# A change to a kernel

A Trainium2 kernel in raw Bass. Each change is traced through the code before it is run; then its result is given, and at the end why.

## The inputs

From the reference program:

~~~python
D_MODEL = 1024
BATCH = 1
SEQ = 256
DEPTH = 2
DEEPNORM_ALPHA = (2 * DEPTH) ** 0.25
DEEPNORM_BETA = (8 * DEPTH) ** -0.25
LN_EPS = 1e-5
RMS_EPS = 1e-6
NUM_BUCKETS = 32
REL_MAX_DIST = 2048
REL_HEADS = 4
GDN_HEADS = 6
GDN_DK = 128
GDN_DV = 128
GDN_CONV = 4
GDN_CHUNK = 64
GDN_QK = GDN_HEADS * GDN_DK
GDN_V = GDN_HEADS * GDN_DV
SWA_CONFIGS = ((128, 1), (512, 4), (2048, 16))
SWA_GROUPS = len(SWA_CONFIGS)
SWA_HEADS = 4
SWA_HEAD_DIM = 64
SWA_BLOCK = 128
SWA_QKV = SWA_GROUPS * SWA_HEADS * SWA_HEAD_DIM
SWA_OUT = SWA_HEADS * SWA_HEAD_DIM
DIFF_HEADS = 4
DIFF_HEAD_DIM = 64
DIFF_QK = DIFF_HEADS * 2 * DIFF_HEAD_DIM
DIFF_V = DIFF_HEADS * 2 * DIFF_HEAD_DIM
Q_BLOCK = 128
GLA_HEADS = 4
GLA_DK = 64
GLA_DV = 128
GLA_GATE_RANK = 16
GLA_GATE_TAU = 16.0
GLA_CHUNK = 64
GLA_QK = GLA_HEADS * GLA_DK
GLA_V = GLA_HEADS * GLA_DV
D_FF = 2816
FFN_CONV = 3
EVEN_SIZES = (GDN_QK, GDN_QK, GDN_V, GDN_V, GDN_HEADS, GDN_HEADS, SWA_QKV, SWA_QKV, SWA_QKV)
N_MIXERS = 2
def setup_inputs(seed=0):
    out = dict(first_inputs(seed))
    for name, value in second_inputs(seed + 1).items():
        if name != "x":
            out[name + "_2"] = value
    return out
def setup_inputs(seed=0):
    import zlib
    import numpy as np
    out = dict(_drawn_inputs(seed))
    spreads = {}
    factors = {'gdn_norm_w': 3.852,
     'diff_lambda': 3.701,
     'diff_norm_w': 2.851,
     'gla_b_gate': 3.303,
     'gla_norm_w': 3.129,
     'ffn_conv_b': 2.767,
     'ret_gn_g_2': 8.0,
     'router_b_2': 4.097}
    for name, (base, spread) in spreads.items():
        noise = np.random.default_rng([zlib.crc32(name.encode()), seed]).standard_normal(out[name].shape)
        drawn = base * np.exp(spread * noise) if base else spread * noise
        out[name] = jnp.asarray(drawn.astype(out[name].dtype))
    for name, factor in factors.items():
        out[name] = (out[name] * factor).astype(out[name].dtype)
    return out
~~~

## The kernel

This version passes the check below. Parts that the changes do not touch are left out, as marked.

~~~python
import math
from contextlib import ExitStack
import numpy as np
import concourse.bass as bass
from concourse import mybir
F32 = mybir.dt.float32
F32R = mybir.dt.float32r
I32 = mybir.dt.int32
ALU = mybir.AluOpType
ACT = mybir.ActivationFunctionType
X = mybir.AxisListType.X
ALPHA = 4 ** 0.25
LAM0 = 0.8 - 0.6 * math.exp(-0.3)
LQ = math.log(128 ** -0.5)
SLOTS = 3
# ... lines 16 to 36 left out
    def did(self, *key):
        self.n += 1
        if key:
            self.at[key] = self.n
        return 1
# ... lines 42 to 47 left out
    def wait_ge(self, sem, v):
        if self.seen.get(id(sem), 0) < v:
            self.seen[id(sem)] = v
            self.e.wait_ge(sem, v)
# ... lines 52 to 83 left out
    def take(self, key, ring):
        n = self.turn.get(ring, 0)
        self.turn[ring] = n + 1
        b = ring[n % len(ring)]
        self.of[key], before, self.last[b] = b, self.last.get(b), key
        return self.aps[b], before
# ... lines 90 to 97 left out
def weave(units, steps, width, fill=0):
    left, live, at, out, k = list(range(units)), [], {}, [], 0
    while left or live:
        while left and len(live) < width:
            u = left.pop(0)
            live.append(u)
            at[u] = 0
        for u in list(live):
            out.append((u, at[u]))
            at[u] += 1
            if at[u] == steps:
                live.remove(u)
        if k < fill:
            out.append((None, k))
            k += 1
    return out + [(None, j) for j in range(k, fill)]
ADA = 13
R8 = tuple(range(8))
# ... lines 116 to 120 left out
SWA = weave(8, 4, 3, 12)
L2 = [(None, 0)] + [(u, k if u is not None else k + 1) for u, k in weave(6, 2, 3, 5)]
GDN = [(u, 0) for u in range(4)] + [(None, 0), (None, 1)] \
    + [(u, k + 1 if u is not None else k + 2) for u, k in weave(4, 16, 4, 4 + ADA)]
# ... lines 125 to 131 stand in the diff
def chunks(kind, *srcs):
    return [(src, kind, c) for src in srcs for c in range(4)]
# ... lines 134 to 140 stand in the diff
def moe_loads(l, lo, hi):
    return [(w, l, p) for q in range(lo, hi) for w in ("mg", "mu", "md") for p in PAIR[q]]
def all_loads():
# ... lines 144 to 147 left out
    out += ffn(0)
    ada = [("ada", 2 + k // 6, k % 6) for k in range(12)]
# ... lines 150 to 156 stand in the diff
LOADS = all_loads()
EXTRA = [(5, 6, 7, 3, 4), (6, 7, 4, 5, 3)]
ABOVE = [(5, 6, 7), (6, 7)]
def all_slots():
    out, used, last, turn, seen, narrow = {}, {}, {}, 0, [0, 0], 0
    for name in LOADS:
        if name[0] in NARROW:
# ... lines 164 to 167 left out
            continue
# ... lines 169 to 179 left out
PLACE = all_slots()
# ... lines 181 to 237 left out
def emit(nc, ctx, ins, out):
    _, kat, _ = consts()
# ... lines 240 to 242 left out
    def sb(name, cols, dt=F32):
        return ctx.enter_context(nc.sbuf_tensor(name, [128, cols], dt))
    def sem(name):
        return ctx.enter_context(nc.semaphore(name))
    masks = kat["m1"][0]
    with ExitStack() as st:
        def over(name, *dims, dt=F32R):
            return st.enter_context(nc.sbuf_tensor(name, [128, *dims], dt))
# ... lines 251 to 256 left out
    with ExitStack() as st:
        st.enter_context(nc.sbuf_tensor("below_xTs", [128, ncon + 2048], F32))
        xth = st.enter_context(nc.sbuf_tensor("xth", [128, 8, 256], F32R))
# ... lines 260 to 265 left out
    ring = sb("ring", SLOTS * 4096)
# ... lines 267 to 273 left out
    gate = sb("gate", 1024)
# ... lines 275 to 278 left out
    psum = ctx.enter_context(nc.psum_tensor("ps", [128, 8, 512], F32))
    scratch = nc.dram_tensor("scratch", [4, 384], F32)
    s_pe, s_dve, s_act, s_pool = sem("pe_done"), sem("dve_done"), sem("act_done"), sem("pool_done")
    s_x = [sem(f"x{h}_landed") for h in range(2)]
    s_par = sem("params_landed")
    s_ring = [sem(f"ring{i}_landed") for i in range(WIDE)]
# ... lines 285 to 289 left out
    ps = Banks([psum[:, i, :] for i in range(8)], (v, a))
# ... lines 291 to 296 left out
    def R(name):
# ... lines 298 to 318 left out
    def chunk(n, i):
        src, kind, c = CHUNKS[n][i]
# ... lines 321 to 323 left out
    def half_arrived(name, h):
        n, count, _ = PLACE[name]
        return s_half[2 * n + h], 16 * count
    def arrived(name):
        n, count, _ = PLACE[name]
# ... lines 329 to 333 left out
    class Arena:
        def __init__(self, stack, n, cols):
            self.ap, self.top, self.cols = stack.enter_context(nc.sbuf_tensor(f"arena{n}", [128, cols], F32)), 0, cols
        def take(self, cols):
            self.top += cols
            assert self.top <= self.cols, (self.top, self.cols)
            return self.ap[:, self.top - cols:self.top]
    def fr(stack, name, *dims):
        return stack.enter_context(nc.sbuf_tensor(name, [128, *dims], F32R))
    class Mem:
        pass
    E, F, O, B, M, Q = Mem(), [Mem(), Mem()], Mem(), Mem(), [Mem(), Mem()], Mem()
    def rows(ap, n, w):
        return ap.rearrange("p (n m) -> p n m", n=n)
    with ExitStack() as st:
# ... lines 349 to 351 left out
        E.oT = rows(m.take(2048), 8, 256)
        top = m.top
# ... lines 354 to 357 left out
        m.top = top
# ... lines 359 to 361 left out
        m.top = here
        E.u = [{k: m.take(384) for k in ("a", "b", "DT", "EG", "LT", "QK", "E", "D", "kbe", "vb")} for _ in range(4)]
        m.top = 23000
# ... lines 365 to 373 left out
    with ExitStack() as st:
# ... lines 375 to 382 left out
        O.oT = rows(O.oTf, 8, 256)
# ... lines 384 to 387 left out
        O.sS = [m.take(512) for _ in range(4)]
        O.sP = [m.take(256) for _ in range(4)]
        O.two = [m.take(512), O.sS[0]]
        O.qs = [m.take(512) for _ in range(2)]
        O.ks = [m.take(512) for _ in range(2)]
        O.ee = [m.take(512) for _ in range(2)]
        O.acc = [m.take(512) for _ in range(2)]
        O.mt = [m.take(512) for _ in range(2)]
        O.qd, O.kdT, O.kdt, O.Sg = (rows(m.take(256), 2, 128) for _ in range(4))
    with ExitStack() as st:
        B.olo = fr(st, "oTlo", 8, 256)
        m = Arena(st, 4, 5014 + 2 * 4096 - 2048)
        B.gk = m.take(1024)
        B.xT = rows(m.ap[:, m.top:m.top + 2048], 8, 256)
        B.vs = m.take(2048).rearrange("p (t n) -> p t n", t=2)
        B.qk = rows(m.take(4096), 16, 256)
        B.az = [m.take(384) for _ in range(5)]
        B.sp = [m.take(384) for _ in range(5)]
    for l in range(2):
        with ExitStack() as st:
            m = Arena(st, 5 + 2 * l, 3470)
            M[l].eids = st.enter_context(nc.sbuf_tensor(f"eids{l}", [128, 8], I32))
            M[l].qs, M[l].rk, M[l].co, M[l].col = (m.take(n) for n in (96, 32, 48, 42))
            M[l].spt, M[l].rem = m.take(96), m.take(16)
            M[l].xg = rows(m.take(2048), 8, 256)
            M[l].gk = m.take(1024)
            M[l].hTf, M[l].hd = M[l].gk[:, 0:512], M[l].gk[:, 512:1024]
            M[l].hT = rows(M[l].hTf, 4, 128)
            M[l].yh, M[l].pm = fr(st, f"yhi{l}", 1024), fr(st, f"seats{l}", 2, 256)
# ... lines 417 to 420 left out
            M[l].ringx = st.enter_context(nc.sbuf_tensor(f"ringx{l}", [128, (WIDE - SLOTS) * 4096], F32))
            M[l].xh, M[l].xl = ([ap[:, h, :] for h in range(2)] for ap in (xhi, xlo))
    with ExitStack() as st:
        Q.glo, Q.ghi = (fr(st, f"gated{i}", 16, 256) for i in range(2))
    with ExitStack() as st:
        m = Arena(st, 6, 5014 + 3 * 4096)
        Q.gT = rows(m.take(4096), 16, 256)
        Q.qk = rows(m.take(4096), 16, 256)
        Q.xT = rows(m.ap[:, m.top:m.top + 2048], 8, 256)
        Q.vr = m.take(4096).rearrange("p (t n) -> p t n", t=2)
        Q.dec = kc[:, masks:masks + 2048]
        Q.cs = m.take(512)
        Q.tmpr = [m.take(512) for _ in range(3)]
        Q.rtmp = [m.take(384) for _ in range(3)]
        Q.gk = xTs[:, 0:1024]
        Q.otmp = [m.take(512) for _ in range(3)]
        Q.raw = Q.tmpr + Q.otmp
# ... lines 438 to 459 left out
    def tensor():
        def bank(*key, ring=R8):
            ap, before = ps.take(key, ring)
            if before is not None:
                t.wait_ge(*ps.emptied(before))
            return ap
# ... lines 466 to 486 left out
        def first_tiles(n, src, tag, xT=xT):
# ... lines 488 to 502 left out
            banks = [bank(tag, c) for c in range(2)]
# ... lines 504 to 534 left out
        def down_part(banks, src, lhs, rows_):
            view = slot(src, 4)
            t.wait_ge(*arrived(src))
            for k in rows_:
                for h in range(2):
                    for c in range(2):
                        r = mm(banks[2 * h + c], lhs[:, k, h * 128:h * 128 + 128], view[:, k, c * 512:c * 512 + 512],
                               k == 0, False)
# ... lines 543 to 552 stand in the diff
                for q, (w, xx) in enumerate(((hi, xth), (hi, xtl), (lo, xth))):
                    r = mm(b[:, 0:256], w[:, k, :], xx[:, k, :], k == 0 and q == 0, k == 7 and q == 2)
            r.then_inc(s_pe, t.did(tag, j))
# ... lines 556 to 564 stand in the diff
                for h in range(2):
                    tk = slice(h * 128, h * 128 + 128)
                    for k in range(2):
                        for q, (w, xx) in enumerate(((hi, xth), (lo, xth), (hi, xtl))):
                            r = mm(banks[h], xx[:, 2 * c + k, tk], w[:, k, :], c + k + q == 0, (c, k, q) == (3, 1, 2))
                    if c == 3 and h == 0:
                        r.then_inc(s_pe, t.did(tag, h))
                r.then_inc(s_pe, t.did(*((tag, h) if c == 3 else ())))
                t.note("part", n, i + c)
            t.note("used", src)
        def down_split(n, tag, i0, high, low, ready, among={}):
            banks = [bank(tag, i) for i in range(4)]
            total = len(CHUNKS[n]) - i0
            order = [(f, h) for f in range(total - 4) for h in range(2)] \
                + [(f, h) for h in range(2) for f in range(total - 4, total)]
            for f, h in order:
                if h == 0 and f in among:
                    among[f]()
                _, hi, lo = chunk(n, i0 + f)
                t.wait_ge(*v("split", n, i0 + f))
                t.wait_ge(*ready(f))
                tk = slice(h * 128, h * 128 + 128)
                for c in range(2):
                    cc = slice(c * 512, c * 512 + 512)
                    for q, (x_, w) in enumerate(((high(f), hi), (high(f), lo), (low(f), hi))):
                        r = mm(banks[2 * h + c], x_[:, tk], w[:, 0, cc], f == 0 and q == 0, f == total - 1 and q == 2)
                if f == total - 1:
                    r.then_inc(s_pe, t.did(*tag, "half", h))
                elif h == 1:
                    r.then_inc(s_pe, t.did())
                if h == 1:
                    t.note("part", n, i0 + f)
                    if f % 4 == 3:
                        t.note("used", CHUNKS[n][i0 + f][0])
# ... lines 599 to 602 left out
        def down(srcs, tag, lhs, banks=None):
            total = 4 * len(srcs)
            begun = banks is not None
            banks = banks or [bank(tag, i) for i in range(4)]
# ... lines 607 to 621 left out
        def ada_piece(s, k):
# ... lines 623 to 633 left out
            if k:
                i, j = 2 * s + (k - 1) // 6, (k - 1) % 6
                t.wait_ge(*a("adr", i, j))
                b = bank("ada", i, j)
# ... lines 638 to 648 stand in the diff
        def three(key, l, r, more=None):
            b = bank(*key)
            for i in range(3):
                k = mm(b[:, i * 128:i * 128 + 128], l(i), r(i), True, more is None)
                if more is not None:
# ... lines 654 to 665 left out
        def even():
# ... lines 667 to 690 left out
            for u, k in SWA:
# ... lines 692 to 695 left out
                base, nk, nt = (h % 2) * 64, 128 * (th + 1), 3 * (th + 1)
# ... lines 697 to 742 left out
            banks = [bank(("dn", 0), i) for i in range(4)]
# ... lines 744 to 763 left out
            for h in range(2):
# ... lines 765 to 767 left out
                r.then_inc(s_pe, t.did("dn", 0, "half", h))
# ... lines 769 to 819 left out
        def ffn(l):
# ... lines 821 to 832 left out
            banks = [bank("dn", n, i) for i in range(4)]
# ... lines 834 to 848 left out
        def odd():
# ... lines 850 to 869 left out
            for u, k in DIFF:
                if u is None:
# ... lines 872 to 879 left out
                    if k == 12:
# ... lines 881 to 883 left out
                        for h in range(4):
                            base = (h % 2) * 64
# ... lines 886 to 888 left out
                    kind, j = AMONG[k]
# ... lines 890 to 926 left out
            for h in range(4):
                base = (h % 2) * 64
# ... lines 929 to 933 left out
            banks = [bank(("dn", 2), i) for i in range(4)]
# ... lines 935 to 944 left out
        def gla_level(i):
# ... lines 946 to 959 left out
                               qv[64 * aa:64 * aa + 64, seg * 128:seg * 128 + 128], True, True)
                    r.then_inc(s_pe, t.did("gl", i, th, aa))
# ... lines 962 to 980 stand in the diff
                    zb = ps("sbz", u)
                    t.wait_ge(*g("sbs", u))
                    mm(zb[:, 0:256], K("ntri"), B.sp[m][:, 0:256], False, False)
# ... lines 984 to 994 stand in the diff
            down_split(4, ("dn", 4), 20, lambda f: xth[:, f, :], lambda f: B.olo[:, f, :], lambda f: v("sbo", 2 * f + 1))
            t.note("pre", 4)
        def moe(l):
            n, m = 5 + 2 * l, M[l]
            x_transposed(n)
            o = pat["rw"][0]
# ... lines 1001 to 1140 left out
        def ret():
# ... lines 1142 to 1149 left out
            for u, k in RETU:
                if u is None:
                    kind, j = GATES[k]
# ... lines 1153 to 1160 left out
                if k == 0:
# ... lines 1162 to 1164 left out
                    mm(b[:, 256:384], Q.qk[:, 8 + u, 128:256], Q.qk[:, u, 128:256], True, True).then_inc(s_pe, t.did("rs", u))
# ... lines 1166 to 1191 left out
    def vector():
# ... lines 1193 to 1195 left out
        def ts(o, i, s1, s2, op0, op1=None):
            v.own()
            return v.tensor_scalar(o, i, s1, s2, op0, op1)
# ... lines 1199 to 1201 left out
        def copy(o, i):
            v.own()
            return v.tensor_copy(o, i)
# ... lines 1205 to 1210 left out
        def x_transposed(n, cols=None, split=None, xT=xT):
            for h in range(2):
                for kp in range(2):
# ... lines 1214 to 1229 left out
                    if split is not None:
                        hi, lo = (ap[:, 4 * kp:4 * kp + 4, h * 128:h * 128 + 128] for ap in split)
                        v.wait_ge(*a("xhi", n, h, kp))
                        tt(lo, dst, hi.bitcast(F32), ALU.subtract).then_inc(s_dve, v.did("xsp", n))
        def norm(n, src, gated, last=False):
            st = small[:, 600:624]
            v.note("pre", n)
            for h in range(2):
                v.wait_ge(*t("dn", n, "half", h))
                for c in range(2):
                    xx = x[:, h, c * 512:c * 512 + 512]
                    b = src(2 * h + c)
                    if gated:
                        d = tmpn[:, c * 512:c * 512 + 512]
                        tt(d, b, gate[:, c * 512:c * 512 + 512], ALU.mult).then_inc(s_dve, v.did("free", *key_of(n, 2 * h + c)))
# ... lines 1245 to 1254 left out
                ts(st[:, 4 * h + 2:4 * h + 3], mv[:, 1:2], 1e-5, None, ALU.add).then_inc(s_dve, v.did("var", n, h))
# ... lines 1256 to 1268 left out
        def ada_piece(s, k):
# ... lines 1270 to 1276 left out
            if j == 5:
                sh, sc = mods[:, 24 * i:24 * i + 8], mods[:, 24 * i + 8:24 * i + 16]
                o = 8 * (3 + i)
# ... lines 1280 to 1289 stand in the diff
        def evac_rows(tag, h, dst):
            v.wait_ge(*t(tag, h))
            copy(dst, ps(tag, h)[:, 0:dst.shape[1]]).then_inc(s_dve, v.did("free", tag, h))
            v.note(tag, h)
        def even():
# ... lines 1295 to 1298 left out
            for n in range(12):
# ... lines 1300 to 1307 left out
                if n < 6 or n % 2:
                    v.wait_ge(*t("qb", n))
                    src = ps("qb", n)[:, 0:256]
                    if n < 6:
                        ts(E.qbk[:, n, :], src, 0.125, None, ALU.mult).then_inc(s_dve, v.did("free", "qb", n))
# ... lines 1313 to 1323 left out
            ts(small[:, 24:36], small[:, 24:36], 1.0, None, ALU.add).then_inc(s_dve, v.did())
# ... lines 1325 to 1336 left out
            ts(small[:, 84:96], small[:, 48:60], -1.0, None, ALU.mult).then_inc(s_dve, v.did())
# ... lines 1338 to 1379 left out
            norm(0, lambda i: ps(("dn", 0), i), False)
# ... lines 1381 to 1393 left out
        def swa(u, k):
# ... lines 1395 to 1408 left out
            elif k == 1:
                v.wait_ge(*a("sw_exp", u))
                recip(sm[:, 2:3], sm[:, 1:2]).then_inc(s_dve, v.did())
                ts(sS[:, 0:3 * nk], sS[:, 0:3 * nk], sm[:, 2:3], None, ALU.mult).then_inc(s_dve, v.did("sw_p", u))
# ... lines 1413 to 1460 left out
                        tt(m["D"], m["D"], ps("gEA", u, lev)[:, 0:384], ALU.subtract) \
# ... lines 1462 to 1472 left out
        def low_half(n, i):
            if i < len(CHUNKS[n]):
                part, hi, lo = chunk(n, i)
                v.wait_ge(*a("hi", n, i))
                v.tensor_tensor(lo, part, hi.bitcast(F32), ALU.subtract).then_inc(s_dve, v.did("split", n, i))
        def ffn_split(l, i):
# ... lines 1479 to 1484 left out
            if i < 44:
                hi, lo = (w[:, q].rearrange("p (k n) -> p k n", k=8) for q in range(2))
                part = view[:, :, c * 128:c * 128 + 128]
            else:
                hi, lo, part = w[:, 0], w[:, 1], view[:, c, :]
            v.tensor_tensor(lo, part, hi.bitcast(F32), ALU.subtract).then_inc(s_dve, v.did("split", n, i))
# ... lines 1491 to 1498 left out
        def ffn(l):
# ... lines 1500 to 1502 left out
            def split(i):
# ... lines 1504 to 1520 left out
            norm(n, lambda i: ps("dn", n, i), False)
        def odd():
# ... lines 1523 to 1537 left out
            ts(small[:, 205:206], small[:, 204:205], -LAM0, None, ALU.add).then_inc(s_dve, v.did())
            ts(small[:, 206:207], C("dnw"), 1.0 - LAM0, None, ALU.mult).then_inc(s_dve, v.did())
            Bq = O.Bc.rearrange("p (n t m) -> p n t m", n=2, t=2)
            for u, k in DIFF:
# ... lines 1542 to 1565 left out
                kind, j = AMONG[k]
# ... lines 1567 to 1572 left out
            for h in range(4):
                v.wait_ge(*t("glo", h))
                copy(O.oT[:, 4 + h, :], ps("glo", h)[:, 0:256]).then_inc(s_dve, v.did("free", "glo", h))
# ... lines 1576 to 1583 left out
            norm(2, lambda i: ps(("dn", 2), i), False)
        def gates():
# ... lines 1586 to 1597 left out
            ts(O.la, O.la, -1.0 / 16, None, ALU.mult).then_inc(s_dve, v.did())
# ... lines 1599 to 1602 left out
        def diff(u, k):
# ... lines 1604 to 1615 left out
            elif k == 1:
                v.wait_ge(*a("df_exp", u))
                recip(sm[:, 4:6], sm[:, 2:4]).then_inc(s_dve, v.did())
                ts(sm[:, 5:6], sm[:, 5:6], small[:, 205:206], None, ALU.mult).then_inc(s_dve, v.did())
                ts(sS[:, 0:nk], sS[:, 0:nk], sm[:, 4:5], None, ALU.mult).then_inc(s_dve, v.did())
# ... lines 1621 to 1654 left out
                    v.note("glm", i, th)
        def sb_stage():
            stage_begins(3)
# ... lines 1658 to 1675 stand in the diff
                    stt(B.sp[u % 5], ps("sbz", u)[:, 0:384], 0.0, B.az[u % 5], ALU.max, ALU.add).then_inc(s_dve, v.did("sbs", u))
                elif k == 2:
                    base, n = (u % 2) * 64, u // 2
                    v.wait_ge(*t("sbo", u))
                    o, hi = ps("sbo", u)[base:base + 64, 0:256], xth[base:base + 64, n, :]
# ... lines 1681 to 1690 stand in the diff
            stage_begins(n - 1)
            cols = after(n - 1)
# ... lines 1693 to 1726 left out
            ts(sel, sel, 1.0, 1e30, ALU.subtract, ALU.mult).then_inc(s_dve, v.did())
# ... lines 1728 to 1731 left out
            tt(q[:, 80:82], q[:, 78:80], q[:, 76:78], ALU.subtract).then_inc(s_dve, v.did("top", n))
            v.wait_ge(*a("top", n))
            ts(q[:, 82:84], q[:, 80:82], 1.0, None, ALU.add).then_inc(s_dve, v.did())
# ... lines 1735 to 1744 left out
            ts(m.rk, ps("cnt", n)[:, 0:32], 1.0, None, ALU.subtract).then_inc(s_dve, v.did())
            def seats(i):
# ... lines 1747 to 1750 left out
                for weighted in (False, True):
                    for j, pair in enumerate(GROUPS[i]):
                        for e in range(2):
                            p, o = PAIR[pair][e % len(PAIR[pair])], 128 * j + 64 * e
                            for h in range(2):
                                chosen, rank, weight = where(l, p, h)
                                dst, by, key = (m.pw, weight, "pw") if weighted else (m.pm, chosen, "pm")
                                v.tensor_scalar(dst[:, h, o:o + 64], K("iota")[:, 0:64], rank, by, ALU.is_equal, ALU.mult) \
                                    .then_inc(s_dve, v.did(key, n, i))
            def again(j):
                mx = q[:, 90:91]
                ts(ov, m.rem, 64.5, None, ALU.is_gt).then_inc(s_dve, v.did())
                tt(wv, ov, K("e16")[:, 0:16], ALU.mult).then_inc(s_dve, v.did())
                red(mx, wv).then_inc(s_dve, v.did())
                ts(hot, wv, mx, None, ALU.is_equal).then_inc(s_dve, v.did())
# ... lines 1766 to 1773 left out
                ts(mx, mx, -1.0, 16.0, ALU.mult, ALU.add).then_inc(s_dve, v.did())
                ts(mx, mx, 15.0, None, ALU.min).then_inc(s_dve, v.did())
                copy(m.eids[:, j:j + 1], mx).then_inc(s_dve, v.did("eids", n, j))
                if j == 0:
                    red(mx, m.rem).then_inc(s_dve, v.did())
                    ts(mx, mx, 64.5, None, ALU.is_gt).then_inc(s_dve, v.did())
# ... lines 1780 to 1818 left out
            ts(rkx, ps("cnt", n)[:, 0:32], 1.0, None, ALU.subtract).then_inc(s_dve, v.did())
# ... lines 1820 to 1834 left out
        def ret():
# ... lines 1836 to 1846 left out
            ts(ang, ang, K("freq"), None, ALU.mult).then_inc(s_dve, v.did())
            for name, dst, shift in (("sin", Q.cs[:, 256:512], 0.0), ("cos", Q.cs[:, 0:256], 0.25)):
                ts(kq, ang, 1.0 / (2 * math.pi), shift, ALU.mult, ALU.add).then_inc(s_dve, v.did())
# ... lines 1850 to 1854 left out
                if shift:
                    ts(dst, dst, math.pi / 2, None, ALU.add).then_inc(s_dve, v.did())
                ts(dst, dst, math.pi, -math.pi, ALU.min, ALU.max).then_inc(s_dve, v.did(name))
            sinT, cosT = Q.cs[:, 256:512], Q.cs[:, 0:256]
            def rotated(n):
# ... lines 1860 to 1864 left out
                tt(Q.qk[:, n, :], raw, t2, ALU.add).then_inc(s_dve, v.did("rq", n))
            def centered(j):
                for h in range(2):
# ... lines 1868 to 1871 left out
                    ts(mean, mean, 1.0 / 256, None, ALU.mult).then_inc(s_dve, v.did())
# ... lines 1873 to 1882 left out
            def gated(f):
# ... lines 1884 to 1886 left out
                stt(g_, Q.qk[:, u + 8 * d, :], C("rgn", f, f + 1), g_, ALU.mult, ALU.mult).then_inc(s_dve, v.did("gated", f))
# ... lines 1888 to 1893 left out
            for u, k in RETU:
                if u is None:
                    kind, j = GATES[k]
# ... lines 1897 to 1915 left out
                elif k == 2:
                    v.wait_ge(*a("rv", u))
                    for d in range(2):
                        tt(Q.qk[:, u + 8 * d, :], o[:, d * 256:d * 256 + 256], w[:, 0:256], ALU.mult).then_inc(s_dve, v.did("unit", u))
            for f in range(16):
                low_half(6, i + f + 3)
                if 0 < f < 9:
                    gated_low(7 + f)
# ... lines 1924 to 1930 stand in the diff
        odd()
        ffn(1)
# ... lines 1933 to 1937 left out
    def scalar():
# ... lines 1939 to 1941 left out
        def copy(o, i):
            return act(o, i, ACT.Copy)
# ... lines 1944 to 1949 left out
        def x_transposed(n, cols=None, split=None, halves=None, xT=xT):
            for h in range(2):
                if h and halves is not None:
                    act(halves[0], x[:, 0, :], ACT.Copy).then_inc(s_act, a.did("xhi", n, 0))
                for kp in range(2):
# ... lines 1955 to 1968 left out
                    if split is not None:
                        if on_v:
                            a.wait_ge(*v("xT", n, h, kp))
                        copy(split[0][:, 4 * kp:4 * kp + 4, h * 128:h * 128 + 128], dst).then_inc(s_act, a.did("xhi", n, h, kp))
        def high_half(n, i):
            if i < len(CHUNKS[n]):
                part, hi, _ = chunk(n, i)
                src, _, c = CHUNKS[n][i]
                a.wait_ge(*half_arrived(src, c // 2))
                if i >= 4:
                    a.wait_ge(*t("part", n, i - 4))
                a.activation(hi, part, ACT.Copy).then_inc(s_act, a.did("hi", n, i))
        def rms(key, dst, bank, scale, eps, add=None):
# ... lines 1982 to 1987 left out
        def evac_rows(tag, h, dst):
            a.wait_ge(*t(tag, h))
            copy(dst, ps(tag, h)[:, 0:dst.shape[1]]).then_inc(s_act, a.did("free", tag, h))
            a.note(tag, h)
# ... lines 1992 to 1997 left out
        def even():
# ... lines 1999 to 2019 left out
            act(small[:, 120:126], R("alog"), ACT.Exp).then_inc(s_act, a.did("alog_exp"))
# ... lines 2021 to 2023 left out
            for u, k in SWA:
# ... lines 2025 to 2028 left out
                base, nt = (h % 2) * 64, 3 * (th + 1)
# ... lines 2030 to 2102 left out
                copy(m["D"], ps("gD", u)[:, 0:384]).then_inc(s_act, a.did("free", "gD", u))
# ... lines 2104 to 2113 left out
        def ffn(l):
            n, m = 1 + 2 * l, F[l]
            fw, fb = C(f"fw{l}"), C(f"fb{l}")
            def high(i):
# ... lines 2118 to 2128 left out
                a.activation(w, part, ACT.Copy).then_inc(s_act, a.did("hi", n, i))
# ... lines 2130 to 2165 left out
        def odd():
# ... lines 2167 to 2187 left out
            for u, k in DIFF:
                if u is None:
# ... lines 2190 to 2197 left out
                    kind, j = AMONG[k]
# ... lines 2199 to 2228 left out
                elif k == 3:
                    a.wait_ge(*t("dfo", u))
                    copy(O.oT[:, h, th * 128:th * 128 + 128], ps("dfo", u)[:, 0:128]).then_inc(s_act, a.did("free", "dfo", u))
# ... lines 2232 to 2239 left out
        def sb_stage():
            tables("natural_log_exp_and_others")
            stage_begins(3)
# ... lines 2243 to 2260 stand in the diff
                    a.wait_ge(*t("sbz", u))
                    if u >= 5:
                        a.wait_ge(*t("sbo", u - 5))
                    act(az, z, ACT.Abs).then_inc(s_act, a.did())
                    act(az, az, ACT.Exp, scale=-1.0).then_inc(s_act, a.did())
                    act(az, az, ACT.Ln, bias=1.0).then_inc(s_act, a.did("sbl", u))
                else:
# ... lines 2268 to 2275 stand in the diff
            stage_begins(n - 1)
            cols = after(n - 1)
# ... lines 2278 to 2290 left out
            copy(m.gk.rearrange("p (k n) -> p k n", k=8),
                 bc(mods[:, 24 * i + 16:24 * i + 24].rearrange("p (k a) -> p k a", a=1), [128, 8, 128])).then_inc(s_act, a.did("gk", i))
            for c in range(2):
                a.wait_ge(*t("gate", i, c))
                copy(gate[:, 512 * c:512 * c + 512], ps("gate", i, c)).then_inc(s_act, a.did("free", "gate", i, c))
            a.wait_ge(*v("top", n))
            act(q[:, 80:82], q[:, 80:82], ACT.Exp).then_inc(s_act, a.did("top", n))
# ... lines 2298 to 2351 left out
        def ret():
# ... lines 2353 to 2385 left out
            for u, k in RETU:
                if u is None:
                    kind, j = GATES[k]
# ... lines 2389 to 2438 left out
    def gpsimd():
        def load_rows(i):
            g.own()
            for c in range(2):
                g.dma_start(lnp[:, 1024 * c:1024 * c + 1024], ins["rows"][2 * i + c:2 * i + c + 1, :].broadcast_to([128, 1024])) \
# ... lines 2444 to 2448 left out
        def rows_applied(n):
            g.wait_ge(s_row, 32 * n)
            g.wait_ge(*v("xT", n, 1))
            if n in (1, 3):
                g.wait_ge(*v("xsp", n))
            if n in (5, 7):
                g.wait_ge(*a("xhi", n, 1))
# ... lines 2456 to 2466 stand in the diff
        def norm(n):
            g.note("early", n)
            g.note("pre", n)
            for h in range(2):
                st = small[:, 600 + 4 * h:604 + 4 * h]
                g.wait_ge(*v("var", n, h))
                g.tensor_tensor(st[:, 3:4], st[:, 2:3], half[:, 0:1], ALU.pow).then_inc(s_pool, g.did("rstd", n, h))
        def ffn(l):
            n, m = 1 + 2 * l, F[l]
            stage_begins(n - 1)
            rows_applied(n)
# ... lines 2478 to 2487 left out
        def odd():
            stage_begins(1)
            rows_applied(2)
# ... lines 2491 to 2497 left out
                    g.own()
                    g.tensor_tensor(O.acc[th], O.acc[th], O.mt[th], ALU.add).then_inc(s_pool, g.did("gla", i, th))
# ... lines 2500 to 2512 stand in the diff
                    g.wait_ge(*a("sbe", u))
                    keep(B.az[u % 5]).then_inc(s_pool, g.did("sba", u))
            norm(4)
        def plain(n):
            stage_begins(n - 1)
            rows_applied(n)
# ... lines 2519 to 2550 left out
    def sync():
        def load(name, src):
            i, _, old = PLACE[name]
            if name[0] in NARROW:
                for h in range(2):
# ... lines 2556 to 2561 left out
                    s.dma_start(ring[:, i * 4096 + lo:i * 4096 + lo + 2048], src[:, lo:lo + 2048]).then_inc(s_half[2 * i + h], 16)
# ... lines 2563 to 2567 left out
            if i >= SLOTS and (old is None or old[1] != name[1]) and i not in ABOVE[name[1]]:
                s.wait_ge(*(v("sbo", 15) if not name[1] else t("used", ("wro", 3)) if i == 3 else v("unit", 7)))
# ... lines 2570 to 2612 left out
    def _(e):
# ... lines 2614 to 2617 left out
    def _(e):
# ... lines 2619 to 2621 left out
    def _(e):
# ... lines 2623 to 2625 left out
    def _(e):
# ... lines 2627 to 2629 left out
    def _(e):
        s.begin(e)
        sync()
def kernel(**inputs):
# ... lines 2634 to 2638 left out
    def tiles(w, kt, cols):
        n = w.shape[1] // cols
        return w.reshape(kt, 128, n, cols).transpose(2, 1, 0, 3).reshape(n, 128, kt * cols)
# ... lines 2642 to 2650 left out
    ins = {"x": a["x"][0]}
    ins["we"] = tiles(_np.concatenate([we[:, 0:3072], we[:, 3084:4620]], 1), 8, 512)
    ins["wev"] = tiles(we[:, 4620:5132], 8, 512)
    ins["wev2"] = tiles(we[:, 5132:5388], 8, 256)
    ins["woe"] = rowtiles(a["w_out_even"][0], 4)
    ins["woo"] = rowtiles(a["w_out_odd"][0], 4)
    ins["wo"] = tiles(_np.concatenate([wo[:, 0:1024], wo[:, 1536:2048], wo[:, 2560:3072]], 1), 8, 512)
    ins["wov"] = tiles(_np.concatenate([wo[:, 1024:1536], wo[:, 2048:2560]], 1), 8, 512)
    for l in range(2):
        u = a["ffn_w_up"][l].reshape(1024, 2, 11, 256).transpose(0, 2, 1, 3).reshape(1024, 5632)
        ins[f"wu{l}"] = tiles(u, 8, 512)
        d = a["ffn_w_down"][l]
        ins[f"wd{l}"] = rowtiles(d[0:2560], 4)
        ins[f"wdl{l}"] = rowtiles(d[2560:2816], 2)
# ... lines 2665 to 2672 stand in the diff
    ins["wrv"] = tiles(wr[:, 2048:4096], 8, 512)
    ins["wro"] = rowtiles(a["ret_w_out_2"][0], 4)
    ins["mg"] = _np.concatenate([tiles(w, 8, 512) for w in a["moe_w_gate_2"].reshape(32, 1024, 512)])
    ins["mu"] = _np.concatenate([tiles(w, 8, 512) for w in a["moe_w_up_2"].reshape(32, 1024, 512)])
    ins["md"] = _np.concatenate([rowtiles(w, 4) for w in a["moe_w_down_2"].reshape(32, 512, 1024)])
# ... lines 2678 to 2694 left out
    rows = []
# ... lines 2696 to 2710 left out
~~~

## The check

Each version is built for the chip and then run in the instruction-level simulator with its race detector on. The run must end, and the outputs must be finite and agree with the reference within bounds. A version can fail by a data race, a semaphore race, a deadlock, NaN or inf, wrong values, a read of memory that it has not written, or a refusal by the build. The simulator fills memory that was never written with NaN and refuses most reads of bytes that still belong to an earlier tile.

## Change 1, to the kernel above

~~~diff
--- before.py
+++ after.py
@@ -125,7 +125,10 @@
 AMONG = [("po", 12), ("ada", 0), ("po", 13), ("ada", 1), ("po", 14), ("po", 15), ("vd", 0), ("ada", 2), ("vd", 1)] \
     + [("ada", k) for k in range(3, ADA)]
 DIFF = weave(8, 4, 2, len(AMONG))
-SBU = weave(16, 3, 4)
+SB_FILL = [[("T", 1, 1)], [("T", 1, 2)], [("T", 1, 3)], [("T", 2, 0)], [("T", 2, 1)], [("T", 2, 2), ("T", 2, 3)], [("R", 5, 0)],
+           [("T", 3, 0), ("T", 3, 1)], [("T", 3, 2), ("T", 3, 3)]]
+SBU = weave(16, 3, 4, len(SB_FILL))
+UPPER = (4, 5, 6, 7)
 GATES = [("vr", 2)] + [("g", i) for i in range(8, 12)] + [("vr", 3)] + [("g", i) for i in range(12, 16)]
 RETU = weave(8, 3, 3, len(GATES))
 GATED = {4: (0, 1), 5: (2, 3, 4, 5), 6: (6,), 7: (7,)}
@@ -134,7 +137,8 @@
 RET_CH = chunks("T", *[("wr", j) for j in range(1, 6)]) + chunks("R", ("wrv", 0), ("wrv", 1)) \
     + chunks("R", ("wrv", 2)) + chunks("T", ("wr", 6)) + chunks("R", ("wrv", 3)) + chunks("T", ("wr", 7)) \
     + chunks("D", *[("wro", j) for j in range(4)])
-SB_CH = chunks("T", *[("ws", j) for j in range(1, 4)]) + chunks("R", ("ws", 4), ("ws", 5)) + chunks("D", ("wso", 0), ("wso", 1))
+SB_CH = chunks("R", ("ws", 4)) + chunks("T", ("ws", 1), ("ws", 2)) + chunks("R", ("ws", 5)) + chunks("T", ("ws", 3)) \
+    + chunks("D", ("wso", 0), ("wso", 1))
 CHUNKS = {4: SB_CH, 6: RET_CH}
 NARROW = ("ws", "wso", "wr", "wrv", "wro")
 LEVELS = (0, 1, 2, 4, 8, 16, 32, 64)
@@ -150,7 +154,7 @@
     out += [("wo", 0), ("wo", 1), ("wo", 2), ("wov", 0), ("wo", 3)] + ada[:2] + [("wov", 1)] + ada[2:]
     out += [("woo", 0), ("woo", 1)] + ffn(1)
     one, two = moe_loads(0, 0, 12), moe_loads(1, 0, 12)
-    out += [("ws", j) for j in range(6)] + one[:3] + [("wso", 0), ("wso", 1)] + one[3:]
+    out += [("ws", j) for j in (0, 4, 1, 2, 5, 3)] + one[:3] + [("wso", 0), ("wso", 1)] + one[3:]
     out += [("wr", j) for j in range(6)] + [("wrv", 0), ("wrv", 1), ("wrv", 2), ("wr", 6), ("wrv", 3), ("wr", 7)]
     out += two[:2] + [("wro", j) for j in range(4)] + two[2:]
     return out
@@ -543,10 +547,10 @@
             r.then_inc(s_pe, t.did())
             if k == 3:
                 t.note("used", src)
-        def tile_split(n, i, tag, j):
+        def tile_split(n, i, tag, j, ring=R8):
             src, _, c = CHUNKS[n][i]
             _, hi, lo = chunk(n, i)
-            b = bank(tag, j)
+            b = bank(tag, j, ring=ring)
             t.wait_ge(*v("xsp", n))
             t.wait_ge(*v("split", n, i))
             for k in range(8):
@@ -556,9 +560,10 @@
             t.note("part", n, i)
             if c == 3:
                 t.note("used", src)
-        def rows_split(n, i, tag):
+        def rows_split(n, i, tag, ring=R8):
             src = CHUNKS[n][i][0]
-            banks = [bank(tag, h) for h in range(2)]
+            banks = [bank(tag, h, ring=ring) for h in range(2)]
+            t.wait_ge(*v("xsp", n))
             for c in range(4):
                 _, hi, lo = chunk(n, i + c)
                 t.wait_ge(*v("split", n, i + c))
@@ -638,11 +643,11 @@
                 for c in range(4):
                     r = mm(b[:, c:c + 1], adr[(k - 1) % 2][:, 128 * c:128 * c + 128], four, True, True)
                 r.then_inc(s_pe, t.did("ada", i, j))
-        def gate_row(i, gk, by):
+        def gate_row(i, gk, by, ring=R8):
             w = gk.rearrange("p (k n) -> p k n", k=8)
             t.wait_ge(*by("gk", i))
             for c in range(2):
-                b = bank("gate", i, c)
+                b = bank("gate", i, c, ring=ring)
                 for k in range(4):
                     r = mm(b[:, 128 * k:128 * k + 128], w[:, 4 * c + k, :], ident, True, True)
                 r.then_inc(s_pe, t.did("gate", i, c))
@@ -962,19 +967,24 @@
             t.note("gl", i)
         def sb_stage():
             first_tiles(4, ("ws", 0), "ps", B.xT)
-            for i in range(12):
-                tile_split(4, i, "ps", 4 + i)
-            for j in range(2):
-                rows_split(4, 12 + 4 * j, f"vs{j}")
-            gate_row(0, B.gk, v)
+            rows_split(4, 0, "vs0")
+            tile_split(4, 4, "ps", 4)
             for u, k in SBU:
+                if u is None:
+                    for kind, j, c in SB_FILL[k]:
+                        if kind == "T":
+                            tile_split(4, CHUNKS[4].index((("ws", j), "T", c)), "ps", 4 * j + c, UPPER)
+                        else:
+                            gate_row(0, B.gk, v, UPPER)
+                            rows_split(4, 12, "vs1", UPPER)
+                    continue
                 base, n = (u % 2) * 64, u // 2
                 m = u % 5
                 if k == 0:
                     zb = bank("sbz", u, ring=(0, 1, 2, 3))
                     kk, qq = B.qk[base:base + 64, 8 + n, :], B.qk[base:base + 64, n, :]
-                    t.wait_ge(*v("ps", n))
-                    t.wait_ge(*a("ps", 8 + n))
+                    t.wait_ge(*v("ps", 4 * (n // 2) + n % 2))
+                    t.wait_ge(*a("ps", 4 * (n // 2) + n % 2 + 2))
                     mm(zb[:, 0:256], kk[:, 0:128], qq, True, False)
                     mm(zb[:, 256:384], kk[:, 128:256], qq[:, 128:256], False, False).then_inc(s_pe, t.did("sbz", u))
                 elif k == 1:
@@ -984,11 +994,10 @@
                     mm(zb[:, 128:256], neg1[:, :], B.sp[m][:, 256:384], False, False)
                     mm(zb[:, 256:384], K("ntri"), B.sp[m][:, 256:384], False, True).then_inc(s_pe, t.did("sbc", u))
                 else:
-                    b = bank("sbo", u, ring=(4, 5, 6, 7))
+                    b = bank("sbo", u, ring=UPPER)
                     o = b[base:base + 64, :]
                     t.wait_ge(*g("sba", u))
-                    t.wait_ge(*v("vs0", 1))
-                    t.wait_ge(*a("vs1", 1))
+                    t.wait_ge(*(v("vs0", 1) if u < 8 else a("vs1", 1)))
                     mm(o[:, 0:256], B.vs[:, 0, u * 64:u * 64 + 64], B.az[m][:, 0:256], True, False)
                     mm(o[:, 128:256], B.vs[:, 1, u * 64:u * 64 + 64], B.az[m][:, 256:384], False, True) \
                         .then_inc(s_pe, t.did("sbo", u))
@@ -1280,10 +1289,11 @@
                 tt(lnc[:, o:o + 8], C("lng", o, o + 8), sc, ALU.mult).then_inc(s_dve, v.did())
                 tt(lnc[:, 64 + o:72 + o], C("lnb", o, o + 8), sc, ALU.mult).then_inc(s_dve, v.did())
                 tt(lnc[:, 64 + o:72 + o], lnc[:, 64 + o:72 + o], sh, ALU.add).then_inc(s_dve, v.did("lnc", i))
-        def gate_row(i, gk):
+        def gate_columns(i, gk):
             w = gk.rearrange("p (k n) -> p k n", k=8)
             copy(w, bc(mods[:, 24 * i + 16:24 * i + 24].rearrange("p (k a) -> p k a", a=1), [128, 8, 128])) \
                 .then_inc(s_dve, v.did("gk", i))
+        def gate_evacuated(i):
             for c in range(2):
                 v.wait_ge(*t("gate", i, c))
                 copy(gate[:, 512 * c:512 * c + 512], ps("gate", i, c)).then_inc(s_dve, v.did("free", "gate", i, c))
@@ -1658,18 +1668,33 @@
             x_transposed(4, after(3), (xth, xtl), B.xT)
             for i in range(3):
                 low_half(4, i)
-            for n in range(20):
-                if n < 8:
+            def q_tile(j, c):
+                if c < 2:
+                    n = 4 * j + c
                     v.wait_ge(*t("ps", n))
-                    ts(B.qk[:, n, :], ps("ps", n)[:, 0:256], 0.125, None, ALU.mult).then_inc(s_dve, v.did("free", "ps", n))
+                    ts(B.qk[:, 2 * j + c, :], ps("ps", n)[:, 0:256], 0.125, None, ALU.mult).then_inc(s_dve, v.did("free", "ps", n))
                     v.note("ps", n)
-                if n >= 3:
-                    low_half(4, n)
+            for c in range(2):
+                q_tile(0, c)
+            for i in range(3, 8):
+                low_half(4, i)
             for h in range(2):
                 evac_rows("vs0", h, B.vs[:, h, 0:512])
-            gate_row(0, B.gk)
+            q_tile(1, 0)
+            i = 8
             for u, k in SBU:
-                if k == 0:
+                if u is None:
+                    if k == 6:
+                        gate_evacuated(0)
+                    for kind, j, c in SB_FILL[k]:
+                        for _ in range(1 if kind == "T" else 4):
+                            low_half(4, i)
+                            i += 1
+                        if kind == "T":
+                            q_tile(j, c)
+                    if k == 5:
+                        gate_columns(0, B.gk)
+                elif k == 0:
                     v.wait_ge(*a("sbl", u))
                     if u >= 5:
                         v.wait_ge(*t("sbc", u - 5))
@@ -1681,10 +1706,9 @@
                     copy(hi, o).then_inc(s_dve, v.did())
                     tt(B.olo[base:base + 64, n, :], o, hi.bitcast(F32), ALU.subtract).then_inc(s_dve, v.did("free", "sbo", u))
                     v.note("sbo", u)
-                    if u % 4 == 3:
-                        low_half(4, 20 + u // 4)
-            for i in range(24, 28):
+            while i < 28:
                 low_half(4, i)
+                i += 1
             norm(4, lambda i: ps(("dn", 4), i), True)
         def moe(l):
             n, m = 5 + 2 * l, M[l]
@@ -1924,7 +1948,8 @@
                 if f < 8:
                     gated(8 + f)
                 if f == 9:
-                    gate_row(2, Q.gk)
+                    gate_columns(2, Q.gk)
+                    gate_evacuated(2)
             norm(6, lambda i: ps(("dn", 6), i), True)
         even()
         ffn(0)
@@ -2243,18 +2268,30 @@
             x_transposed(4, after(3), (xth, xtl), xT=B.xT)
             for i in range(4):
                 high_half(4, i)
-            for n in range(4, 20):
-                if 8 <= n < 16:
+            def k_tile(j, c):
+                if c >= 2:
+                    n = 4 * j + c
                     a.wait_ge(*t("ps", n))
-                    copy(B.qk[:, n, :], ps("ps", n)[:, 0:256]).then_inc(s_act, a.did("free", "ps", n))
+                    copy(B.qk[:, 6 + 2 * j + c, :], ps("ps", n)[:, 0:256]).then_inc(s_act, a.did("free", "ps", n))
                     a.note("ps", n)
-                high_half(4, n)
-            for h in range(2):
-                evac_rows("vs1", h, B.vs[:, h, 512:1024])
+            for c in (2, 3):
+                k_tile(0, c)
+            for i in range(4, 8):
+                high_half(4, i)
+            i = 8
             for u, k in SBU:
+                if u is None:
+                    for kind, j, c in SB_FILL[k]:
+                        for _ in range(1 if kind == "T" else 4):
+                            high_half(4, i)
+                            i += 1
+                        if kind == "T":
+                            k_tile(j, c)
+                        else:
+                            for h in range(2):
+                                evac_rows("vs1", h, B.vs[:, h, 512:1024])
+                    continue
                 if k == 2:
-                    if u % 4 == 3:
-                        high_half(4, 20 + u // 4)
                     continue
                 az, z = B.az[u % 5], ps("sbz", u)[:, 0:384]
                 if k == 0:
@@ -2268,8 +2305,9 @@
                     a.wait_ge(*t("sbc", u))
                     act(az, z, ACT.Exp).then_inc(s_act, a.did("free", "sbz", u))
                     a.note("sbe", u)
-            for i in range(24, 28):
+            while i < 28:
                 high_half(4, i)
+                i += 1
             a.note("pre", 4)
         def moe(l):
             n, m = 5 + 2 * l, M[l]
@@ -2456,11 +2494,11 @@
                 g.wait_ge(*v("h", n, 0))
             for h in range(2):
                 g.wait_ge(*t("xT", n, h, 1))
-                if n in (4, 6):
-                    g.wait_ge(*v("split", n, (9 if n == 4 else 19) + 4 * h))
+                if n == 6:
+                    g.wait_ge(*v("split", n, 19 + 4 * h))
                 g.tensor_tensor(x[:, h, :], x[:, h, :], lnp[:, 0:1024], ALU.mult).then_inc(s_pool, g.did())
-                if n in (4, 6):
-                    g.wait_ge(*v("split", n, (11 if n == 4 else 21) + 4 * h))
+                if n == 6:
+                    g.wait_ge(*v("split", n, 21 + 4 * h))
                 g.own()
                 g.tensor_tensor(x[:, h, :], x[:, h, :], lnp[:, 1024:2048], ALU.add).then_inc(s_pool, g.did("gx", n))
             load_rows(n)
@@ -2500,13 +2538,14 @@
             norm(2)
         def sb_stage():
             stage_begins(3)
-            rows_applied(4)
             def keep(ap):
                 d = ap.rearrange("p (n m) -> p n m", n=3)[:, 0:3:2, :]
                 return g.e.affine_select(out=d, in_=d, compare_op=ALU.is_gt, fill=0.0, base=0, pattern=[[0, 2], [1, 128]],
                                          channel_multiplier=-1)
             for u, k in SBU:
-                if u is not None and k == 0:
+                if u is None and k == 6:
+                    rows_applied(4)
+                elif u is not None and k == 0:
                     g.wait_ge(*v("sbs", u))
                     keep(B.sp[u % 5]).then_inc(s_pool, g.did("sbs", u))
                 elif u is not None and k == 1:
@@ -2665,8 +2704,9 @@
     ins["ada"] = _np.concatenate([tiles(w, 8, 512) for w in a["ada_w_2"].reshape(4, 1024, 3072)])
     def by_tile(w):
         return w.reshape(-1, 128, 8, 4, 128).transpose(0, 1, 3, 2, 4).reshape(w.shape)
-    ws = tiles(a["sb_w_in_2"][0], 8, 512)
-    ins["ws"] = _np.concatenate([by_tile(ws[0:4]), ws[4:6]])
+    ws = a["sb_w_in_2"][0]
+    qk = [ws[:, o + 256 * j:o + 256 * j + 256] for j in range(4) for o in (0, 1024)]
+    ins["ws"] = _np.concatenate([by_tile(tiles(_np.concatenate(qk, 1), 8, 512)), tiles(ws[:, 2048:3072], 8, 512)])
     ins["wso"] = rowtiles(a["sb_w_out_2"][0], 4)
     wr = a["ret_w_in_2"][0]
     ins["wr"] = by_tile(tiles(_np.concatenate([wr[:, 0:2048], wr[:, 4096:6144]], 1), 8, 512))
~~~

### Trace

1. The diff, hunk by hunk.
- `SB_FILL`, `SBU`, `UPPER`: nine fill items are woven into the attention units, and banks 4 to 7 get a name.
- `SB_CH` and the load order: ws 0, 4, 1, 2, 5, 3, then wso.
- `tile_split`, `rows_split`, `gate_row` (PE): a `ring` argument, and an `xsp` wait in `rows_split`.
- PE `sb_stage`: 12 tiles and two row blocks no longer all precede the loop. Before it come `first_tiles`, vs0 and tile 4, and the rest go to the fills. The q/k indices change.
- DVE: `gate_columns`/`gate_evacuated`, `q_tile`, a running `i` for `low_half`; `ret` follows the split names.
- ACT: `k_tile`, a running `i` for `high_half`, vs1 evacuation in the loop.
- Pool: `rows_applied(4)` moves to fill 6, and its two `split` throttles for n == 4 go.
- Host: `ws` is repacked as q 256, k 256 per slot.

2. `weave(16, 3, 4, 9)`. Round 0 is units 0-3 at k=0, then fill 0. Round 1 is k=1, fill 1. Round 2 is k=2, fill 2. Rounds 3-5 are units 4-7, rounds 6-8 units 8-11, and rounds 9-11 units 12-15 with no fill. Fills 0-2 give tiles 5, 6, 7; fills 3-5 give 8, 9, then 10 and 11; fill 6 gives the gate and vs1; fills 7 and 8 give 12-15.

3. Are tiles ready before use? Unit 4 has n=2 and needs `v("ps", 4)` and `a("ps", 6)`; unit 6 has n=3 and needs 5 and 7. All are issued by fill 2, before round 3. Unit 8 needs 8 and 10, done by fill 5. Unit 12 needs 12 and 14, done by fill 8. vs1 (fill 6) precedes unit 8's k=2 in round 8. Slots: `2 * j + c` gives q 0..7, and `6 + 2 * j + c` with c in 2, 3 gives 8..15. The host packing puts q columns at c 0, 1 and k columns at c 2, 3. This closes.

4. Chunk counts. ACT and DVE enter the loop at i=8. The fills add 1,1,1,1,1,2,4,2,2 = 15, so i=23 at the end and 23..27 follow, 28 in all. PE uses 5, 6, 7, 8, 9, then 10-11, 12-15, 16-17, 18-19. Chunk 15 is split in fill 6, the fill that uses it. `high_half` 16 waits `part` 12, and PE produces that from chunk 12, split in fill 4. No cycle.

5. Could the UPPER ring deadlock? Takes in order: ps5, ps6, sbo0-3, ps7, ps8, ps9, sbo4-7, ps10, ps11, gate 0-1, vs1 0-1, ps12, ps13, sbo8-11, ps14, ps15, sbo12-15. Each waits on the take four earlier. sbo2 waits on ps5 (DVE fill 0), sbo3 on ps6 (ACT fill 1), ps7 on sbo0 (DVE round 2), gate 0 on sbo6 (DVE round 5), vs1 0 on ps10 (ACT fill 5), sbo8 on vs1 0 (ACT fill 6). Every release precedes its waiter. `gate_columns` is in DVE fill 5, before PE's gate in fill 6. No deadlock.

6. `B.vs` and `B.xT` start at the same arena column. Can vs0's evacuation overwrite `B.xT` while it is read? `first_tiles` comes earlier on PE, and matmuls complete in program order, as the Trainium skill's TensorE page states. The new `t.wait_ge(*v("xsp", n))` puts vs0 after the subtractions, and each of those waited on ACT's `xhi` copy. `evac_rows("vs0", ...)` waits on PE. Closed.

7. Pool: `rows_applied(4)` still waits `v("xT", 4, 1)` and `t("xT", 4, h, 1)`, so the transposes have finished reading `x`. The removed `split` waits guard weight halves, which Pool does not touch. Closed.

8. What do the moved tiles read? `tile_split` multiplies `xx[:, k, :]` for all eight k with `(hi, xth), (hi, xtl), (lo, xth)`; `rows_split` reads the same `xth` and `xtl`. `x_transposed(4, after(3), (xth, xtl), B.xT)` fills both before the loop. They must keep x until tile 15.

9. Who else writes `xth` in the loop? DVE at k == 2 has `o, hi = ps("sbo", u)[base:base + 64, 0:256], xth[base:base + 64, n, :]` and `copy(hi, o)`. The attention output goes into `xth` row block n, and `down_split` later reads `xth[:, f, :]` as its high half. Before the change every tile and row block stood ahead of the loop on PE, so the input was dead by then. Now units 0-3 overwrite `xth[:, 0, :]` and `xth[:, 1, :]` in round 2, while tiles 7 to 15 and vs1 still need them.

10. Is the pair ordered anyway? Tile 7 on PE follows sbo3 and waits for three things: its bank, `v("xsp", 4)`, and `v("split", 4, 7)`. The bank's earlier key is sbo0, by the count in step 5, so the wait is `("free", "sbo", 0)`. The last two were met before the loop. The write of unit 0 is therefore ordered before tile 7.

11. Unit 1 writes `xth[64:128, 0, :]` after `("free", "sbo", 0)`, waiting only on `t("sbo", 1)`, which PE issues before tile 7. Units 2 and 3 write `xth[:, 1, :]` likewise. PE's other waits in rounds 0-2 name Pool's `sbs` and `sba`, ACT's `ps`, earlier DVE ticks (`ps`, `xsp`, `split`, `vs0`) and bank releases, none at or past unit 1's copy. So tile 7's read of `xth[64:128, 0, :]` and DVE's copy into it are ordered in neither direction. The architecture page of the Trainium skill says engines run in parallel and synchronise only by semaphores.

12. Could `xth` be another buffer in one of the places? It is allocated once with shape [128, 8, 256], and the printed uses name it directly. The lines left out around the allocation cannot separate the uses, since `down_split` needs what DVE wrote and `tile_split` needs what `x_transposed` wrote under the same name.

13. Consequence for values: unit 0's overwrite always precedes tile 7, so tile 7 contracts attention output in place of x for 64 input features. Tiles 8 to 15 and vs1 read still more replaced blocks. Results would be wrong on any schedule.

14. Weighing. Staging, rings, chunk counts and packing close. One fault is certain: `xth` is reused as the attention output while projections still read it. It is both an unordered access (units 1-3 against tile 7) and a corruption of values. The race detector meets the unordered pair in round 2, well before any output is compared, so a data race is the forecast, with wrong values behind it.

Verdict before the run: it fails with a data race (chance of passing: 3 in 100).

### Result

The version failed with a data race.

~~~text
RaceCondition: Single-core race (core 0)
READ(xth) without proper synchronization with prior op WRITE(xth) which is DVE instruction #875, but this READ is only synchronized with DVE instructions through #874.
Prior Instruction I-11454 : DVE TensorCopy wait:S[dve_done]>=874 out=[dt.float32r@xth_set+131072:[[2048, 64], [1, 256]]] in=[dt.float32@ps_set+265728:[[4096, 64], [1, 256]]]  update:S[dve_done]++1
Current Instruction I-5040 :  PE Matmult wait:S[dve_done]>=874 out=[dt.float32@ps_set+3072:[[4096, 128], [1, 256]]] in=[dt.float32r@xth_set:[[2048, 128], [1, 256]], dt.float32r@ringhi_set+3072:[[4096, 128], [1, 128]]] start_tensor_calc=True stop_tensor_calc=False tile_size=(128, 128) tile_position=(0, 0) 
~~~

## Trying a fix

Steps 9 to 11 found this. DVE #875 is unit 1's `copy(hi, o)` into `xth` at 131072 = 64 * 2048, partition 64, block 0. I-5040 is tile 7's matmul, synchronised through 874. The attention output needs its own F32R home, live until `down_split`, while `xth` keeps x.

~~~diff
--- before.py
+++ after.py
@@ -400,10 +400,13 @@
         O.qd, O.kdT, O.kdt, O.Sg = (rows(m.take(256), 2, 128) for _ in range(4))
     with ExitStack() as st:
+        st.enter_context(nc.sbuf_tensor("below_sb_ohi", [128, 2048], F32))
+        B.ohi = fr(st, "sb_ohi", 8, 256)
+    with ExitStack() as st:
         B.olo = fr(st, "oTlo", 8, 256)
         m = Arena(st, 4, 5014 + 2 * 4096 - 2048)
+        B.qk = rows(m.take(4096), 16, 256)
         B.gk = m.take(1024)
         B.xT = rows(m.ap[:, m.top:m.top + 2048], 8, 256)
         B.vs = m.take(2048).rearrange("p (t n) -> p t n", t=2)
-        B.qk = rows(m.take(4096), 16, 256)
         B.az = [m.take(384) for _ in range(5)]
         B.sp = [m.take(384) for _ in range(5)]
@@ -1002,5 +1005,5 @@
                     mm(o[:, 128:256], B.vs[:, 1, u * 64:u * 64 + 64], B.az[m][:, 256:384], False, True) \
                         .then_inc(s_pe, t.did("sbo", u))
-            down_split(4, ("dn", 4), 20, lambda f: xth[:, f, :], lambda f: B.olo[:, f, :], lambda f: v("sbo", 2 * f + 1))
+            down_split(4, ("dn", 4), 20, lambda f: B.ohi[:, f, :], lambda f: B.olo[:, f, :], lambda f: v("sbo", 2 * f + 1))
             t.note("pre", 4)
         def moe(l):
@@ -1703,5 +1706,5 @@
                     base, n = (u % 2) * 64, u // 2
                     v.wait_ge(*t("sbo", u))
-                    o, hi = ps("sbo", u)[base:base + 64, 0:256], xth[base:base + 64, n, :]
+                    o, hi = ps("sbo", u)[base:base + 64, 0:256], B.ohi[base:base + 64, n, :]
                     copy(hi, o).then_inc(s_dve, v.did())
                     tt(B.olo[base:base + 64, n, :], o, hi.bitcast(F32), ALU.subtract).then_inc(s_dve, v.did("free", "sbo", u))
~~~

`B.ohi` lies over the q rows of `B.qk`. Unit u overwrites only the half row that its own `sbz` read earlier on PE, and waits for `t("sbo", u)`. No space is added. With `B.qk` first, the output ends 4096 columns above the base, likely below the expert slots filled after `sbo` 15. Risks are the alias's placement, left-out stage waits, and a second fault in the new weave hidden by the race. Chance of passing: 77 in 100.

The patched version passed the check.

The run confirms that, with the output in `B.ohi` and `xth` left to x, the check finds no race and accepts the values; the patched version was not run on a chip. The patch cures the fault. It adds no wait and keeps the whole weave. The placement of `B.ohi` over the q rows, and their distance from the expert slots, rest partly on left-out lines; the run tested all hunks together, none alone.

## Why change 1 failed

A buffer may be reused for output only when every read of its old content comes before the write. Before the change, every tile and row block stood ahead of the loop on PE, and the copy waited on `t("sbo", u)`, so PE order protected the reads.

The rule comes from the code; the architecture page of the Trainium skill says engines synchronise only by semaphores. A chip would be harmed: unit 0's overwrite is ordered before tile 7, so wrong input is read even without the race (not run).

The trace in hindsight. Steps 9 to 11 decided it and hold: step 10 foresaw the wait on the bank's release, and step 11 named unit 1's copy as the first write that no wait covers.

The failing run confirms the unordered pair. It does not show the wrong values of step 13, since it stopped at the race; the patched version removes that fault too, because the loop no longer overwrites `xth`. The chunk counts of step 4 and the rings of step 5 are unchanged in the patched version, which passed. Step 6 leaned partly on `first_tiles`, mostly left out.

To carry over. When reads of a buffer are moved later into a loop to fill gaps, check every write, on any engine, that reuses the same buffer: each moved read of the old content must be ordered before that write. A wait that puts the read after the write removes the race but makes the read take the new content.
